# A change to a kernel

A Trainium2 kernel in raw Bass. Each change is traced through the code before it is run; then its result is given, and at the end why.

## The inputs

From the reference program:

~~~python
D_MODEL = 1024
BATCH = 1
SEQ = 256
DEPTH = 2
CHUNK = 64
Q_BLOCK = 128
N_A_LAYERS = DEPTH // 2
N_B_LAYERS = DEPTH - N_A_LAYERS
RWKV_HEAD = 64
RWKV_HEADS = D_MODEL // RWKV_HEAD
DECAY_LORA = 64
ICLR_LORA = 64
GATE_LORA = 160
LNX_EPS = 64e-5
MLA_HEADS = 16
QK_NOPE = 64
QK_ROPE = 32
V_HEAD = 64
Q_LORA = 384
KV_LORA = 256
ROPE_THETA = 10000.0
NEG_INF = -1e30
D_FF = 2816
CONV_W = 3
NORM_EPS = 1e-6
ROPE_THETA_2 = 500000.0
ROPE_FRACTION = 4
N_MIXERS = 2
DIFF_HEAD_DIM = 64
DIFF_HEADS = D_MODEL // (2 * DIFF_HEAD_DIM)
DIFF_V_DIM = 2 * DIFF_HEAD_DIM
DSA_HEAD_DIM = 64
DSA_HEADS = D_MODEL // DSA_HEAD_DIM
DSA_Q_RANK = D_MODEL // 4
IDX_HEADS = 8
IDX_DIM = 64
TOPK_MAX = 256
D_FF_2 = 4 * D_MODEL
N_DIFF_LAYERS = (DEPTH + 1) // 2
N_DSA_LAYERS = DEPTH // 2
_drawn_inputs = setup_inputs
def setup_inputs(seed=0):
    out = dict(first_inputs(seed))
    for name, value in second_inputs(seed + 1).items():
        if name != "x":
            out[name + "_2"] = value
    return out
def setup_inputs(seed=0):
    import zlib
    import numpy as np
    out = dict(_drawn_inputs(seed))
    spreads = {}
    factors = {'ffn_conv_b': 4.873,
     'a_w1': 6.473,
     'a_w2': 6.807,
     'norm_mix_2': 4.338,
     'norm_mlp_2': 3.507,
     'diff_q_norm_2': 8.0,
     'diff_k_norm_2': 8.0,
     'diff_lam_q1_2': 4.913,
     'diff_lam_k1_2': 8.0,
     'diff_subln_2': 5.899,
     'dsa_cq_norm_2': 7.153,
     'dsa_q_norm_2': 8.0,
     'dsa_k_norm_2': 8.0}
    for name, (base, spread) in spreads.items():
        noise = np.random.default_rng([zlib.crc32(name.encode()), seed]).standard_normal(out[name].shape)
        drawn = base * np.exp(spread * noise) if base else spread * noise
        out[name] = __import__('jax').numpy.asarray(drawn.astype(out[name].dtype))
    for name, factor in factors.items():
        out[name] = (out[name] * factor).astype(out[name].dtype)
    return out
~~~

## The kernel

This version passes the check below. Parts that the changes do not touch are left out, as marked.

~~~python
from contextlib import ExitStack
import math
import numpy as np
import concourse.bass as bass
from concourse import mybir
F32 = mybir.dt.float32
F32R = mybir.dt.float32r
I32 = mybir.dt.int32
ALU = mybir.AluOpType
ACT = mybir.ActivationFunctionType
AX_X = mybir.AxisListType.X
P = 128
T = 256
NT = T // P
D = 1024
KT = D // P
# ... lines 17 to 20 left out
LORA = 64
GLORA = 160
# ... lines 23 to 39 left out
COLS = [("g0_mix", 8), ("g0_ffn", 8), ("g1_mix", 8), ("g_kv", 8), ("g1_ffn", 8), ("n0_mix", 8),
# ... lines 41 to 45 left out
CONSTS = [("ident", 128), ("eps", 2), ("blk16", 128), ("sel", 30), ("unit16", 16), ("amask", 384),
# ... lines 47 to 56 left out
def program(nc, d, out_d):
    COL, NCOL = offsets(COLS)
# ... lines 59 to 61 left out
    with ctx:
# ... lines 63 to 70 left out
        def sem(name):
            return ctx.enter_context(nc.semaphore(name))
        ps = ctx.enter_context(nc.psum_tensor("ps", [P, 8, 512], F32))
# ... lines 74 to 78 left out
        cols = sb("cols", [P, NCOL])
# ... lines 80 to 95 left out
        hTh = over("hTh", "hT", 0, [P, KT, T])
        def col(name, k):
            return cols[:, COL[name][0] + k:COL[name][0] + k + 1]
        def gcol(name, k):
            return col(name, 0 if name == "sub" else k)
        def colx(name, k):
            return cols[:, bass.ds(COL[name][0] + k, 1)]
# ... lines 103 to 108 left out
        ident = cst("ident")
        def mask(name):
            return masks[:, MASKS.index(name), :].bitcast(I32)
        class Carve:
            def __init__(self, at=0):
                self.at = at
            def __call__(self, n):
                a = self.at
                self.at += n
# ... lines 118 to 123 stand in the diff
        rows_in = sem("rows_in")
        picks_in = sem("picks_in")
        x_in = sem("x_in")
        a_loaded = [sem("a_loaded0"), sem("a_loaded1")]
# ... lines 128 to 144 left out
        ha_rdy = sem("ha_rdy")
# ... lines 146 to 187 left out
        dn = {n: sem("dn_" + n) for n in
              ["hi", "lo",
               "h2", "l2",
# ... lines 191 to 195 left out
        def std(name, n0, n):
            v = kview(name, n)
            return [(0, 4, n, v[:, 0:4, n0:n0 + n]), (4 * n, 4, n, v[:, 4:8, n0:n0 + n])]
        A = []
        a_at = {}
# ... lines 201 to 211 left out
        add("kvd", std("kv_w_down", 0, KV_LORA + QK_ROPE))
# ... lines 213 to 256 left out
        def tbank(name, i):
            if name == "n0":
                return i
            return 4 + (i + {"n2": J["din"][0], "n3": J["sin"][0]}.get(name, 0)) % 4
        TI = {n: i for i, n in enumerate(["n0", "o0", "nf0", "n1", "o1", "nf1", "n2", "o2", "nm0",
# ... lines 262 to 420 left out
        a_kvd, a_qd, a_qu = a_at["kvd"] % 2, a_at["qd"] % 2, [(a_at["qu"] + s) % 2 for s in range(2)]
        MW = [(kvdh, ringA[:, a_kvd, 0:2304], ringAl[:, a_kvd, 0:2304]),
# ... lines 423 to 489 left out
        PE_N = {(u, name): n + 1 for n, (u, name) in enumerate(
            [(u, name) for u, name, _ in ORDER if name != "sx"])}
        EV_N = {}
        for e in "va":
            for n, (u, name, _) in enumerate([o for o in ORDER if o[2] == e]):
# ... lines 495 to 504 left out
        block = ctx.enter_context(nc.Block())
        @block.sync
        def _(sp):
            xd = d["x"].rearrange("(t p) n -> p t n", p=P)
# ... lines 509 to 516 stand in the diff
                    sp.wait_ge(s, v)
                for off, k, n, src in A[i]:
                    dst = ringA[:, i % 2, off:off + k * n].rearrange("p (k n) -> p k n", k=k)
                    sp.dma_start(dst, src).then_inc(a_loaded[i % 2], 16)
            def ffn_loads(w, gate_up):
                n = INST.index(w)
                a0, g0 = a_at[w], G0[w]
                def load_a(ch, par=None):
                    par = ch if par is None else par
                    ap = (a0 + par) % 2
                    if isinstance(ch, int):
                        s, v = a_last[a0 + ch - 2]
                        sp.wait_ge(s, v)
                    else:
                        sp.wait_ge(al_rdy, ch * 2 + (S0[w] - 2))
                    dst = ringA[:, ap, :].rearrange("p (k j n) -> p k j n", k=KT, j=2)
                    if gate_up:
                        wi = d["ffn_w_in%d" % n].rearrange("(k p) m -> p k m", p=P)
                        for j in range(2):
                            sp.dma_start(dst[:, :, j, :], wi[:, :, bass.ds(ch * 256 + j * DFF, 256)]
                                         ).then_inc(a_loaded[ap], 16)
                    else:
                        wi = d["mlp_w1_%d" % (n - 2)].rearrange("(k p) m -> p k m", p=P)
                        dst = ringA[:, ap, :].rearrange("p (k n) -> p k n", k=KT)
                        for j in range(2):
                            sp.dma_start(dst[:, 4 * j:4 * j + 4, :],
                                         wi[:, 4 * j:4 * j + 4, bass.ds(ch * 512, 512)]
                                         ).then_inc(a_loaded[ap], 16)
                def step(ch, par):
                    bp = (g0 + par) % 2
                    if isinstance(ch, int) and ch < 2:
                        if ch == 0:
                            load_a(0)
                            load_a(1)
                            sp.wait_ge(m_rdy, 2 * MI[w])
                    else:
                        load_a(ch, par)
                        sp.wait_ge(bl_rdy, ch * 2 + (2 * g0 - 2))
# ... lines 555 to 559 left out
                    for j in range(2):
                        src = wo[bass.ds((ch * 2 + j) * kk_ * P, kk_ * P), :].rearrange(
                            "(k p) m -> p k m", p=P)
                        sp.dma_start(dst[:, j], src).then_inc(b_loaded[bp], 16)
                    if w == "mlp0" and isinstance(ch, int) and ch == 1:
                        sp.dma_start(s_uq, kview("w_uqi", 1536)).then_inc(uq_in, 16)
                chunk_walk(sp, w, step)
            load_a(0)
            load_a(1)
            for dst, src in [(w2_sb, d["a_w2"]), (a2_sb, d["a_a2"]), (g2a_sb, d["a_g2"][0:P, :]),
# ... lines 570 to 574 left out
                sp.dma_start(dst, src).then_inc(const_in, 16)
            for i in range(2, a_at["ffn0"]):
                load_a(i)
                if i == a_at["w_r"] + 1:
                    sp.wait_ge(job_rdy, J["az"][0] + 4)
                    sp.dma_start(picks, d["picks"]).then_inc(picks_in, 16)
            sp.wait_ge(*EV_N[7, "sx"])
            sp.dma_start(rows[:, 0:4 * D], d["rows"][:, 0:4 * D].to_broadcast([P, 4 * D])
                         ).then_inc(rows_in, 16)
            ffn_loads("ffn0", True)
            load_a(a_at["kvd"])
            load_a(a_at["qd"])
            sp.wait_ge(m_rdy, 2 * (MI["ffn0"] + 1))
            v = kview("kv_w_up", 2048)
            for k in range(2):
                sp.dma_start(kvuf[:, k * 2048:(k + 1) * 2048], v[:, k, :]).then_inc(dn["kvu"], 16)
# ... lines 591 to 599 left out
            for t in range(NT):
                sp.wait_ge(x_done, x_at(7, t))
                sp.dma_start(out_d.rearrange("(t p) n -> p t n", p=P)[:, t, :], x[:, t, :]
                             ).then_inc(out_done, 16)
            sp.wait_ge(out_done, 32)
        @block.tensor
        def _(pe):
            mm = nc.tensor.matmul
            def wait_a(i):
                pe.wait_ge(a_loaded[i % 2], 32 * (i // 2 + 1))
            def turn16(name):
                if name in ("o1", "o3"):
                    pe.wait_ge(pre["ov"], {"o1": 16, "o3": 40}[name])
                for t in range(NT):
                    if name in XN:
                        pe.wait_ge(xn_rdy, 2 * XN[name] + t + 1)
                    for k in range(KT):
                        o = (k % 2) * T + t * P
                        dst = ps[:, tbank(name, k // 2), o:o + P]
                        if name in LATE:
                            if k == 0:
                                pe.wait_ge(x_done, x_at(NI[name] - 1, t, 1 - t))
                            elif t and k == KT // 2:
                                pe.wait_ge(x_done, x_at(NI[name] - 1, t))
                            last = nc.tensor.transpose(dst, x[:, t, k * P:(k + 1) * P], ident)
# ... lines 625 to 636 stand in the diff
            def wait_hT(name):
                pe.wait_ge(hv_rdy, 4 * (TI[name] + 1))
                pe.wait_ge(ha_rdy, 4 * (TI[name] + 1))
            def job_bank(j):
# ... lines 641 to 657 left out
            def split_slot(a, banks, name=None, done=None, between=None):
                n = A[a][0][2]
                for half in range(2):
                    ks = range(4 * half, 4 * half + 4)
                    pe.wait_ge(ah_rdy, 2 * SPLIT[a] + half + 1)
                    def product(t, left, right, start=False, stop=False, ready=None, ks=ks):
                        for k in ks:
                            if ready is not None and name and t == 0 and k % 2 == 0:
                                pe.wait_ge(ready, 4 * TI[name] + k // 2 + 1)
                            ins = mm(ps[:, banks[t], 0:n], left[:, k, t * P:(t + 1) * P],
                                     right[:, half, (k % 4) * n:(k % 4) * n + n],
                                     start=(start and k == 0), stop=(stop and k == KT - 1))
                        return ins
                    if done is m_rdy and half == 1:
                        pe.wait_ge(al_rdy, 2 * SPLIT[a] + half + 1)
                        for t in range(NT):
                            product(t, hTh, Ah)
                            product(t, hTl, Ah)
                            product(t, hTh, Al, stop=True).then_inc(m_rdy, 1)
                        continue
                    if name and half == 0:
                        for k in ks:
                            for t in range(NT):
                                product(t, hTh, Ah, start=True, ready=ha_rdy, ks=[k])
                        pe.wait_ge(al_rdy, 2 * SPLIT[a] + 1)
                        for t in range(NT):
                            product(t, hTh, Al)
                        for t in range(NT):
                            last = product(t, hTl, Ah, ready=hv_rdy)
                    else:
                        for t in range(NT):
                            product(t, hTh, Ah, start=True, ready=ha_rdy)
# ... lines 690 to 692 left out
                        for t in range(NT):
                            last = product(t, hTh, Al, stop=True)
                            if half == 1 and done is not None:
                                last.then_inc(done, 1)
                    if half == 0 or done is None:
                        last.then_inc(a_used, 1)
                    if half == 0 and between is not None:
# ... lines 700 to 710 left out
            def ffn(w, nf):
                n = INST.index(w)
                g0 = G0[w]
                def first_of_all():
                    pe.wait_ge(ah_rdy, S0[w] + 1)
                    pe.wait_ge(al_rdy, S0[w] + 1)
                    for k in range(KT):
                        if k % 2 == 0:
                            pe.wait_ge(ha_rdy, 4 * TI[n_in] + k // 2 + 1)
                        for part in (Ah, Al):
                            for j in range(2):
                                mm(ps[:, j, 0:T], part[:, 0, k * T + j * P:k * T + j * P + P],
                                   hTh[:, k, :], start=(part is Ah and k == 0), stop=False)
# ... lines 724 to 829 left out
            def block_rows(ch):
                pe.wait_ge(picks_in, 16)
                pe.wait_ge(wk["nblk"], ch + 1)
                for b, widths in enumerate(COLUMNS):
                    for w in widths:
                        i = BLK - 1 - w
                        _b, o, _w = REP[i]
                        last = mm(ps[:, b, o - 512 * b:o - 512 * b + H * w],
                                  picks[:, i * P:(i + 1) * P], nblk[:, :, i + 1:BLK],
# ... lines 839 to 846 stand in the diff
            wl = 2 * LORA + GLORA
            j = J["lora"][0]
            b = job_bank(j)
            for i in range(2):
                xi = fm(MIXES[i][1])
                for k in range(KT):
                    if k % 4 == 0:
                        pe.wait_ge(xs_rdy, 2 * i + k // 4 + 1)
                    o = k * wl + i * LORA
# ... lines 856 to 860 left out
            for q, (o0, n) in enumerate([(2 * LORA, P), (2 * LORA + P, GLORA - P)]):
                for k in range(KT):
                    if q == 0 and k % 4 == 0:
                        pe.wait_ge(xs_rdy, 5 + k // 4)
                    o = k * wl + o0
# ... lines 866 to 868 left out
            for s in range(4):
                b = job_bank(J["k"][0] + s)
                for q in range(2):
                    for i, (w, v) in enumerate(((kwh[:, s % 2, :], kxh), (kwh[:, s % 2, :], kxl),
                                                (kwl[s % 2][:, :], kxh))):
                        if q == 0:
                            pe.wait_ge(*((kp["wh"], s + 1), (kp["xl"], 1), (kp["wl"], s + 1))[i])
# ... lines 876 to 920 left out
            for m, src in enumerate((bT, k2)):
                for jj in range(2):
                    b = job_bank(j)
                    for q in range(4):
                        k = 4 * jj + q
                        last = nc.tensor.transpose(ps[:, b, q * P:(q + 1) * P],
                                                   fm(src)[:, k, 0:P], ident)
# ... lines 928 to 1028 left out
            keep(3, 3)
            out_proj(0)
            keep(7, 7)
            turn16("nf0")
            ffn("ffn0", 1)
            def small_turn(b0, src, kts, n):
                pe.wait_ge(pre["tsm"], n)
                for k in range(kts):
                    for t in range(NT):
                        o = (k % 2) * T + t * P
                        last = nc.tensor.transpose(ps[:, b0 + k // 2, o:o + P],
                                                   src[:, t, k * P:(k + 1) * P], ident)
                last.then_inc(dn["turn"], 1)
            def down(i, b0, w, hi, lo, hi_rdy, lo_rdy):
                n0 = 0 if i == 0 else 4 * TI["n1"]
# ... lines 1044 to 1050 stand in the diff
                        pe.wait_ge(dn["lo"], i + 1)
                    for t in range(NT):
                        for k in range(KT):
                            if rdy is not None and t == 0 and k % 2 == 0:
# ... lines 1055 to 1062 stand in the diff
                    if rdy is not None:
                        pe.wait_ge(rdy, n[0] if rdy is dn["tl"] else n[1])
                    for j in range(4):
                        if rdy is None:
                            job_bank(j0 + j)
                        t, o = j % 2, cols_[j // 2]
                        for k in range(len(wh)):
                            last = mm(ps[:, bank(j0 + j), 0:w], left[:, k, t * P:(t + 1) * P],
                                      right[k][:, o:o + w],
                                      start=(right is wh and left is hi and k == 0),
                                      stop=(right is wl and k == len(wh) - 1))
                        if right is wl:
                            last.then_inc(job_rdy, 1)
            def heads_turn(s0, n, src, h0):
                for s in range(s0, s0 + n):
                    if s >= 4:
                        pe.wait_ge(dn["kto"], s - 3)
                    for i in range(4):
                        h, t = h0 + 2 * (s - s0) + i // 2, i % 2
                        last = nc.tensor.transpose(ps[0:QD, s % 4, i * P:(i + 1) * P],
                                                   src[:, t, h, :], ident)
                    last.then_inc(dn["kt"], 1)
            def turn_blocks(j0, blocks):
                for jj in range((len(blocks) + 1) // 2):
                    b = job_bank(j0 + jj)
                    for i in range(2 * jj, min(2 * jj + 2, len(blocks))):
                        src, w = blocks[i]
                        for t in range(NT):
                            o = (i % 2) * T + t * P
                            last = nc.tensor.transpose(ps[0:w, b, o:o + P], src(t), ident)
                    last.then_inc(job_rdy, 1)
            def attend(layer, qt, kt, v, dv, softs, values=None):
                _, pr, pT = soft(softs)
# ... lines 1096 to 1106 left out
                def turn(h):
# ... lines 1108 to 1116 left out
                    for i in range(3):
                        last = nc.tensor.transpose(ps[:, b, i * P:(i + 1) * P],
                                                   pr[:, (per * h) % 4, i * P:(i + 1) * P], ident)
# ... lines 1120 to 1135 left out
                for h in range(heads):
                    if diff and h == heads - 2:
                        keep(3, 3)
# ... lines 1139 to 1146 left out
            keep(6, 7)
            turn16("n1")
            down(0, 0, KV_LORA + QK_ROPE, h2h, h2l, dn["h2"], dn["l2"])
            down(1, 2, Q_LORA, hTh, hTl, ha_rdy, hv_rdy)
            pe.wait_ge(dn["hi"], 4)
# ... lines 1152 to 1158 left out
            for s in range(2):
                pe.wait_ge(dn["hi"], 5 + s)
                wh, wl = [[w[:, k * 768:(k + 1) * 768] for k in range(3)]
# ... lines 1162 to 1304 left out
        def _(act):
            chain = [0]
            A_ = nc.scalar.activation
# ... lines 1308 to 1324 left out
            def norm(name):
                n = NI[name]
                for t in range(NT):
                    if n:
                        act.wait_ge(x_done, x_at(n - 1, t))
                    else:
                        act.wait_ge(x_in, 16 * (t + 1))
# ... lines 1332 to 1334 left out
            def late_norm(name):
                for t in range(NT):
                    act.wait_ge(x_done, x_at(NI[name] - 1, t))
                    ins = A_(xn[:, t, :], x[:, t, :], ACT.Square, accum_out=st[:, t:t + 1])
                    if LATE[name] == 0:
                        ins.then_inc(rms_rdy, 1)
                        act.wait_ge(rms_rdy, 2 * NI[name] + t + 1)
                if LATE[name]:
                    link(ins)
                    A_(st[:, 2:4], st[:, 0:2], ACT.Sqrt, bias=eps, scale=1.0 / D).then_inc(rms_rdy, 2)
            def scaled(dst, p, t):
                return A_(dst, p, ACT.Copy, scale=st[:, 4 + t:5 + t])
            def turned(name, gain, gain2=None):
                n = TI[name]
                for k in range(4, 8):
# ... lines 1350 to 1353 left out
                    if gain:
                        A_(hT[:, k, :], src, ACT.Copy, scale=col(gain, k)).then_inc(ha_rdy, 1)
                    else:
                        nc.scalar.copy(hT[:, k, :], src).then_inc(ha_rdy, 1)
# ... lines 1358 to 1375 left out
            def turned_split(name, gain=None):
                n = TI[name]
                for b in range(4):
                    act.wait_ge(tp_rdy, 4 * n + b + 1)
                    if gain is None:
                        last = nc.scalar.copy(hTh[:, 2 * b:2 * b + 2, :].rearrange("p k t -> p (k t)"),
                                              ps[:, tbank(name, b), :])
                    for k in (2 * b, 2 * b + 1) if gain else ():
                        last = A_(hTh[:, k, :], ps[:, tbank(name, b), (k % 2) * T:(k % 2) * T + T],
                                  ACT.Copy, scale=gcol(gain, k))
                    last.then_inc(ha_rdy, 1)
            def round_slot(a, half):
                act.wait_ge(a_loaded[a % 2], 32 * (a // 2 + 1))
# ... lines 1389 to 1393 left out
            def round_a(w, ch, par, half):
                a0, g0 = a_at[w], G0[w]
                ap = (a0 + par) % 2
                act.wait_ge(a_loaded[ap], ch * 16 + (32 * ((a0 + par) // 2 + 1) - 16 * par))
# ... lines 1398 to 1411 left out
            def ffn(w, gelu, then=None):
                g0 = G0[w]
                round_b(w, 0, 0, 0)
                def step(ch, par):
                    last = isinstance(ch, int) and ch == NCH[w] - 1
                    for half in range(2):
# ... lines 1418 to 1420 left out
                        if last and half and then is not None:
                            round_slot(a_at[then], 0)
                        if gelu:
                            act.wait_ge(gc_rdy, n)
                            A_(ge[:, half, :], gc[:, half, :], ACT.Gelu_apprx_tanh
                               ).then_inc(ge_rdy, 1)
                        else:
                            act.wait_ge(f1_rdy, n)
                            act.wait_ge(h_rdy, n + -2)
                            if isinstance(ch, int) and ch + half == 0:
                                A_(rl[:, 0, :].rearrange("p (j t) -> p j t", j=2), ps[:, 0:2, 0:T],
                                   ACT.Relu).then_inc(ge_rdy, 1)
                            else:
                                A_(rl[:, half, :], ps[:, 4 + half, :], ACT.Relu).then_inc(ge_rdy, 1)
# ... lines 1435 to 1444 left out
            def turned_queries(put, qz, gain, n):
                act.wait_ge(pre["gt"], 1)
                act.wait_ge(qz_rdy, n)
                for s in range(4):
                    put(s, *[lambda p, i=i: A_(
                        pairs(qz)[64 * i:64 * i + 64, 2 * s:2 * s + 2, i, :],
                        p[64 * i:64 * i + 64, :].rearrange("p (k t) -> p k t", k=2),
                        ACT.Copy, scale=gain[64 * i:64 * i + 64, :])
# ... lines 1453 to 1457 left out
            def feature_copies(j, dst, parts):
                for s in parts:
# ... lines 1460 to 1465 left out
            def k_round(s):
                a = a_at["w_k"] + s // 2
                act.wait_ge(a_loaded[a % 2], 32 * (a // 2 + 1))
                if s >= 2:
                    act.wait_ge(job_rdy, J["k"][0] + s - 1)
                nc.scalar.copy(by_k(kwh[:, s % 2, :]), k_unit(s)).then_inc(kp["wh"], 1)
# ... lines 1472 to 1478 stand in the diff
            j = J["lora"][0]
            job(j, lambda p: A_(lT[0:LORA, 0:T], p[0:LORA, 0:T], ACT.Tanh),
                lambda p: nc.scalar.copy(lT[0:LORA, T:2 * T], p[0:LORA, T:2 * T]))
            act.wait_ge(xs_rdy, 8)
            nc.scalar.copy(kxh[:, :, :], fm(MIXES[3][1])).then_inc(kp["xh"], 1)
            job(j + 1, lambda p: A_(sigg[:, 0:T], p[:, 0:T], ACT.Sigmoid),
                lambda p: A_(sigg[0:GLORA - P, T:2 * T], p[0:GLORA - P, T:2 * T], ACT.Sigmoid))
# ... lines 1486 to 1490 left out
            A_(cs2[:, :, :, :], cs2[:, :, :, :], ACT.Sin).then_inc(wk["cs"], 1)
            feature_copies(J["k"][0], kT_, [2, 3])
            j = J["wz"][0]
            for dst, bias in ((zs, "w0"), (aT, "a0")):
                for s in range(4):
                    job(j, *[lambda p, q=q: A_(fm(dst)[:, 2 * s + q, :], p[:, q * T:(q + 1) * T],
                                               ACT.Sigmoid, bias=col(bias, 2 * s + q))
# ... lines 1498 to 1501 left out
            A_(kinv[0:H, :], ps[0:H, 0, 0:T], ACT.Sqrt).then_inc(wk["kroot"], 1)
# ... lines 1503 to 1526 left out
            A_(eQ, zs, ACT.Exp).then_inc(wk["exp"], 1)
            act.wait_ge(wk["k2d"], 1)
            A_(eN, Lc, ACT.Exp, scale=-1.0).then_inc(wk["exp"], 1)
# ... lines 1530 to 1532 left out
            A_(AR[:, :, :, 1, :], Lc.rearrange("p (k c t) -> p k c t", c=2, t=P), ACT.Exp
               ).then_inc(wk["exp"], 1)
            A_(cl, cl, ACT.Exp).then_inc(wk["exp"], 1)
# ... lines 1536 to 1578 left out
            turned_split("o0")
# ... lines 1580 to 1585 left out
            turned_split("nf0", "g0_ffn")
            ffn_start("ffn0", 1)
            ffn("ffn0", True)
            prime(ACT.Sqrt)
            def round_m(i, rdy, n):
# ... lines 1591 to 1598 stand in the diff
                diff = layer == 1
                per = 2 if diff else 1
                u0, h0 = 16 * layer, [0, 16, 24][layer]
                def turned_p(h):
# ... lines 1603 to 1605 left out
                def squares(h):
                    act.wait_ge(pre["ov"], h0 + h + 1)
                    for t in range(NT):
                        o = (8 * t + h) * P
                        ins = A_(d_sq[:, o:o + P], xn[:, t, h * P:(h + 1) * P], ACT.Square,
                                 accum_out=st[:, 24 + 8 * t + h:25 + 8 * t + h])
                    return ins
                for u in range(16):
# ... lines 1614 to 1619 left out
                    A_(pr[:, i, 0:P], s_[:, (u0 + u) % 3, 0:P], ACT.Exp, bias=nm[:, 0:1],
                       scale=-1.0, accum_out=sm[:, 0:1])
                    A_(pr[:, i, P:384], s_[:, (u0 + u) % 3, P:384], ACT.Exp, bias=nm[:, 1:2],
                       scale=-1.0, accum_out=sm[:, 1:2]).then_inc(pre["e"], 1)
# ... lines 1624 to 1634 left out
                turned_p(16 // per - 1)
                prime(ACT.Sqrt)
                if diff:
                    for h in range(5, 7):
# ... lines 1639 to 1653 stand in the diff
                scaled(m_down[:, t, :], ps[:, t, 0:288], t).then_inc(dn["out"], 1)
            for k in range(2):
                round_m(2 + k, dn["kvu"], 32)
            root("ckv", st[:, 18:20], st[:, 16:18], KV_LORA, eps)
            def latent(n, b0, dst, gain, kts):
                act.wait_ge(dn["turn"], n)
                for k in range(kts):
                    last = A_(dst[:, k, :], ps[:, b0 + k // 2, (k % 2) * T:(k % 2) * T + T], ACT.Copy,
                              scale=col(gain, k))
# ... lines 1663 to 1667 left out
            round_m(4, a_loaded[a_qu[0]], 32 * (a_at["qu"] // 2 + 1))
            root("cq", st[:, 22:24], st[:, 20:22], Q_LORA, eps)
            j = J["kvu"][0]
            for q in range(4):
                if q == 2:
                    round_m(5, a_loaded[a_qu[1]], 32 * ((a_at["qu"] + 1) // 2 + 1))
# ... lines 1674 to 1695 left out
            turned_split("o1")
# ... lines 1697 to 1701 left out
            turned_split("nf1", "g1_ffn")
# ... lines 1703 to 1706 left out
            turned_split("n2", "n0_mix")
            round_slot(a_at["din"], 1)
            late_norm("n2")
# ... lines 1710 to 1715 left out
            for s in range(5):
# ... lines 1717 to 1722 left out
                elif s == 4:
                    act.wait_ge(pre["src2"], 1)
                    A_(d_lam[:, 2:4], d_lam[:, 0:2], ACT.Exp).then_inc(pre["osd"], 1)
# ... lines 1726 to 1730 left out
                if s == 3:
                    turned_queries(lambda i, *f: diff_turned(1 + i, i, *f), d_QZ, col("dqk", 0), 1)
# ... lines 1733 to 1736 left out
            A_(st[:, 40:56], st[:, 24:40], ACT.Sqrt, bias=eps, scale=0.5 / HD).then_inc(pre["osd"], 1)
            round_slot(a_at["wo2"], 0)
            turned_split("o2", "sub")
# ... lines 1740 to 1763 left out
            aside(1, 3, *[lambda p, k=k: A_(s_cqT[:, k, :], p[:, k * T:(k + 1) * T], ACT.Copy,
                                            scale=col("cq_n", k)) for k in range(2)])
# ... lines 1766 to 1782 left out
            for i in range(IDX_H):
# ... lines 1784 to 1786 left out
                A_(s_ixr[:, i % 2, :], ps[:, i % 3, 0:384], ACT.Relu).then_inc(pre["ixr"], 1)
            round_slot(sin + 3, 1)
            round_slot(sin + 4, 0)
            for t in range(NT):
                last = A_(s_sq[:, 2048 + t * 1024:3072 + t * 1024], s_k[:, t, :], ACT.Square)
            last.then_inc(pre["osq"], 1)
            turned_queries(lambda s, *f: aside(5 + s, s, *f), s_QZ, col("sqk", 0), 2)
# ... lines 1794 to 1799 left out
            turned_split("o3")
# ... lines 1801 to 1803 left out
            turned_split("nm1", "n1_mlp")
            ffn_start("mlp1", 1)
            late_norm("nm1")
            ffn("mlp1", False)
        @block.gpsimd
        def _(pool):
# ... lines 1810 to 1815 left out
            def head_gains():
# ... lines 1817 to 1820 left out
                for i, name in enumerate(("dqk", "sqk")):
                    link(G.tensor_tensor(col(name, 0), col(name, 0), col(name, 1), ALU.mult))
                a = CON["turned"][0]
                for name in ("dqk", "sqk"):
                    ins = G.tensor_scalar(col(name, 0), col(name, 0), con[:, a:a + 1],
# ... lines 1826 to 1839 left out
            for p0, p1 in ((32, 64), (64, P)):
                link(G.memset(sigg[p0:p1, T:2 * T], 0.0))
                last = G.memset(g2b_sb[p0:p1, :], 0.0)
                if p1 == P:
                    last.then_inc(pad_rdy, 1)
                else:
# ... lines 1846 to 1852 stand in the diff
            pool.wait_ge(wk["ops"], 1)
# ... lines 1854 to 1860 stand in the diff
                rest_slot(a_at["wo1"], half)
            pool.wait_ge(x_done, x_at(MI["ffn1"], 1))
            empty_halves(d_QZ, 1)
            pool.wait_ge(x_done, x_at(MI["mlp0"], 1))
# ... lines 1865 to 1872 left out
        def _(dve):
# ... lines 1874 to 1879 left out
            def late_scale(name):
                dve.wait_ge(rms_rdy, 2 * NI[name] + 2)
                if LATE[name]:
                    V.reciprocal(st[:, 4:6], st[:, 2:4]).then_inc(rs_rdy, 1)
                else:
                    link(V.tensor_scalar(st[:, 2:4], st[:, 0:2], 1.0 / D, EPS_NORM, ALU.mult, ALU.add))
                    link(V.reciprocal(st[:, 4:6], st[:, 2:4]))
            def norm(name, tiles=range(NT)):
                for t in () if name in LATE else tiles:
                    dve.wait_ge(rms_rdy, 2 * NI[name] + t + 1)
                    link(V.reciprocal(st[:, 4 + t:5 + t], st[:, 2 + t:3 + t]))
                    V.tensor_scalar(diag[:, t, :], ident, st[:, 4 + t:5 + t], None, ALU.mult
                                    ).then_inc(xn_rdy, 1)
            def turned(name, gain, gain2=None):
                n = TI[name]
                for k in range(4):
                    dve.wait_ge(tp_rdy, 4 * n + k // 2 + 1)
                    src = ps[:, tbank(name, k // 2), (k % 2) * T:(k % 2) * T + T]
                    if gain2:
                        V.tensor_scalar(hT2[:, k, :], src, col(gain2, k), None, ALU.mult)
                    if gain:
                        ins = V.tensor_scalar(hT[:, k, :], src, col(gain, k), None, ALU.mult)
# ... lines 1902 to 1931 left out
            def res_plain(mi, name=None):
                if name:
                    late_scale(name)
# ... lines 1935 to 1945 left out
            def turned_split(name, gain=None):
                n = TI[name]
                for b in range(4):
                    dve.wait_ge(ha_rdy, 4 * n + b + 1)
                    if gain is None:
                        last = V.tensor_tensor(
                            hTl[:, 2 * b:2 * b + 2, :].rearrange("p k t -> p (k t)"),
                            ps[:, tbank(name, b), :],
                            hTh[:, 2 * b:2 * b + 2, :].rearrange("p k t -> p (k t)").bitcast(F32),
                            ALU.subtract)
                    for k in (2 * b, 2 * b + 1) if gain else ():
                        last = V.scalar_tensor_tensor(
                            hTl[:, k, :], ps[:, tbank(name, b), (k % 2) * T:(k % 2) * T + T],
                            gcol(gain, k), hTh[:, k, :].bitcast(F32), ALU.mult, ALU.subtract)
                    last.then_inc(hv_rdy, 1)
# ... lines 1961 to 1976 left out
            def ffn(w, layer=None, then=None):
# ... lines 1978 to 1995 left out
                def step(ch, par):
                    last = isinstance(ch, int) and ch == NCH[w] - 1
                    for half in range(2):
                        if last and half and then is not None:
                            rest_slot(a_at[then], 0)
                        if layer is not None:
# ... lines 2002 to 2009 left out
                        if layer is None:
# ... lines 2011 to 2027 left out
                        if half == 0:
                            rest_b(w, ch, par, 1)
                        elif not last:
                            rest_b(w, ch + 1, 1 - par, 0)
# ... lines 2032 to 2038 stand in the diff
            def shifted(k0, k1):
                V.tensor_scalar(xf[:, k0:k1, 0:1], hT[:, k0:k1, 0:1], -1.0, None, ALU.mult)
                link(V.tensor_tensor(xf[:, k0:k1, 1:T], hT[:, k0:k1, 0:T - 1], hT[:, k0:k1, 1:T],
                                     ALU.subtract))
            def mix(n_, half):
                i, buf = MIXES[n_]
                for k in range(4 * half, 4 * half + 4):
                    last = V.scalar_tensor_tensor(fm(buf)[:, k, :], xf[:, k, :],
                                                  col("mu", 8 * i + k), hT[:, k, :],
                                                  ALU.mult, ALU.add)
                last.then_inc(xs_rdy, 1)
            def k_rest(s):
                dve.wait_ge(kp["wh"], s + 1)
                V.tensor_tensor(by_k(kwl[s % 2][:, :]), k_unit(s),
                                by_k(kwh[:, s % 2, :]).bitcast(F32), ALU.subtract
                                ).then_inc(kp["wl"], 1)
            shifted(0, 4)
            mix(0, 0)
            dve.wait_ge(ha_rdy, 4)
# ... lines 2058 to 2099 left out
            for s in range(4):
# ... lines 2101 to 2103 left out
                for k in (2 * s, 2 * s + 1):
                    ins = V.tensor_scalar(fm(kkb)[:, k, :], fm(kT_)[:, k, :], col("k_k", k), None,
# ... lines 2106 to 2308 left out
            def rest_m(i):
                dve.wait_ge(dn["hi"], i + 1)
                V.tensor_tensor(MW[i][2], MW[i][1], MW[i][0].bitcast(F32), ALU.subtract
                                ).then_inc(dn["lo"], 1)
            res_late(1, "g0_fres")
            rest_m(0)
            def attend(layer, dv, softs, scale, add):
                s_, pr, _ = soft(softs)
# ... lines 2317 to 2340 left out
                for u in range(16):
# ... lines 2342 to 2345 left out
                    for i, (lo, hi) in enumerate(((0, P), (P, 384))):
                        ins = V.tensor_tensor_reduce(
                            s1[:, lo:hi], ps[:, 2 + (u0 + u) % 4, lo:hi], add[:, lo:hi],
                            -scale if scale else st[:, 192 + 16 * i + u:193 + 16 * i + u],
# ... lines 2350 to 2374 left out
            def rms_tiles(name, src, n, at, dst, scale=None):
# ... lines 2376 to 2385 left out
            def rotate(x1, x2, turns, tmp, done=None):
# ... lines 2387 to 2393 left out
                if done is not None:
                    ins.then_inc(done, 1)
                else:
                    link(ins)
# ... lines 2398 to 2404 stand in the diff
                    last = V.scalar_tensor_tensor(
# ... lines 2406 to 2411 stand in the diff
            rms_tiles("ckv", m_down[:, :, 0:KV_LORA], KV_LORA, 16, m_ckvn).then_inc(pre["tsm"], 1)
            rest_m(2)
            def latent(n, b0, hi, lo, gain, kts):
                dve.wait_ge(dn["th"], n)
                for k in range(kts):
                    last = V.scalar_tensor_tensor(
                        lo[:, k, :], ps[:, b0 + k // 2, (k % 2) * T:(k % 2) * T + T], col(gain, k),
                        hi[:, k, :].bitcast(F32), ALU.mult, ALU.subtract)
# ... lines 2420 to 2452 left out
            turned_split("o1")
# ... lines 2454 to 2459 left out
            turned_split("nf1", "g1_ffn")
# ... lines 2461 to 2463 left out
            def heads(src, t=None):
                if t is None:
# ... lines 2466 to 2486 left out
            def rope2(src, h, tmp, gains=None, done=None):
                for t in range(NT):
                    s3 = src[:, t, :].rearrange("p (h n) -> p h n", h=h)
                    if gains is None:
# ... lines 2491 to 2496 left out
            turned_split("n2", "n0_mix")
            late_scale("n2")
# ... lines 2499 to 2643 left out
def kernel(**inputs):
# ... lines 2645 to 2649 left out
    parts = {"g0_mix": g["norm_g"][0, 0], "g0_ffn": g["norm_g"][0, 2], "g1_mix": g["norm_g"][1, 0],
# ... lines 2651 to 2656 left out
    for n, names in (("dqk", ("diff_q_norm_2", "diff_k_norm_2")),
                     ("sqk", ("dsa_q_norm_2", "dsa_k_norm_2"))):
        parts[n] = np.concatenate([np.tile(g[v].reshape(-1), 2) for v in names])
# ... lines 2660 to 2673 left out
        "cols": np.concatenate([tiles(parts[n]) for n, _ in COLS], axis=1),
# ... lines 2675 to 2699 left out
~~~

## The check

Each version is built for the chip and then run in the instruction-level simulator with its race detector on. The run must end, and the outputs must be finite and agree with the reference within bounds. A version can fail by a data race, a semaphore race, a deadlock, NaN or inf, wrong values, a read of memory that it has not written, or a refusal by the build. The simulator fills memory that was never written with NaN and refuses most reads of bytes that still belong to an earlier tile.

## Change 1, to the kernel above

~~~diff
--- before.py
+++ after.py
@@ -118,6 +118,7 @@
                 assert self.at <= NAR, self.at
                 return arena[:, a:a + n]
         con_in = sem("con_in")
+        cols_in = sem("cols_in")
         early_in = sem("early_in")
         kp = {n: sem("kp_" + n) for n in ["wh", "wl", "xh", "xl"]}
         const_in = sem("const_in")
@@ -509,8 +510,9 @@
             sp.dma_start(x[:, 0, :], xd[:, 0, :]).then_inc(x_in, 16)
             sp.dma_start(con[:, 0:EARLY], d["con"][:, 0:EARLY]).then_inc(early_in, 16)
             sp.dma_start(x[:, 1, :], xd[:, 1, :]).then_inc(x_in, 16)
+            sp.dma_start(cols[:, :], d["cols"]).then_inc(cols_in, 16)
+            sp.wait_ge(x_in, 16)
             sp.dma_start(con[:, EARLY:], d["con"][:, EARLY:]).then_inc(con_in, 16)
-            sp.dma_start(cols[:, :], d["cols"]).then_inc(con_in, 16)
             def load_a(i):
                 if i >= 2:
                     s, v = a_last[i - 2]
@@ -625,12 +627,18 @@
                         elif name in NI:
                             last = mm(dst, x[:, t, k * P:(k + 1) * P], diag[:, t, :],
                                       start=True, stop=True)
-                            if t == 0 and k == KT - 1 and name != "n0":
-                                keep(2, 0)
+                            if t == 0 and k == KT - 1:
+                                if name == "n0":
+                                    warm(6)
+                                else:
+                                    keep(2, 0)
                         else:
                             last = nc.tensor.transpose(dst, xn[:, t, k * P:(k + 1) * P], ident)
                         if t == 1 and k % 2:
                             last.then_inc(tp_rdy, 1)
+            def warm(n):
+                for _ in range(n):
+                    mm(ps[:, 7, 0:P], ident, ident, start=True, stop=True)
             def keep(n, b):
                 for _ in range(n):
                     mm(ps[:, b, 0:T], ident, con[:, 0:T], start=True, stop=True)
@@ -839,8 +847,9 @@
                                   start=True, stop=True)
                     last.then_inc(wk["nrep"], 1)
             pe.wait_ge(early_in, 16)
+            warm(6)
             turn16("n0")
-            pe.wait_ge(con_in, 32)
+            pe.wait_ge(con_in, 16)
             keep(10, 7)
             a = a_at["lora"]
             wait_a(a)
@@ -1044,7 +1053,10 @@
                 wh = MW[i][0].rearrange("p (k n) -> p k n", k=KT)
                 wl = MW[i][2].rearrange("p (k n) -> p k n", k=KT)
                 pe.wait_ge(dn["hi"], i + 1)
-                for left, right, rdy in ((hi, wh, hi_rdy), (lo, wh, lo_rdy), (hi, wl, None)):
+                rest, low = (hi, wl, None), (lo, wh, lo_rdy)
+                parts = ((hi, wh, hi_rdy), rest, low) if i == 0 else ((hi, wh, hi_rdy), low, rest)
+                for part in parts:
+                    left, right, rdy = part
                     if rdy is None:
                         if i == 1:
                             small_turn(0, m_ckvn, 2, 1)
@@ -1055,8 +1067,8 @@
                                 pe.wait_ge(rdy, n0 + k // 2 + 1)
                             last = mm(ps[:, b0 + t, 0:w], left[:, k, t * P:(t + 1) * P], right[:, k, :],
                                       start=(right is wh and left is hi and k == 0),
-                                      stop=(rdy is None and k == KT - 1))
-                        if rdy is None:
+                                      stop=(part is parts[2] and k == KT - 1))
+                        if part is parts[2]:
                             last.then_inc(dn["pe"], 1)
             def up(j0, w, cols_, hi, lo, wh, wl, n):
                 for left, right, rdy in ((hi, wh, None), (lo, wh, dn["tl"]), (hi, wl, dn["lo"])):
@@ -1472,7 +1484,7 @@
             act.wait_ge(early_in, 16)
             prime(ACT.Sqrt)
             norm("n0")
-            act.wait_ge(con_in, 32)
+            act.wait_ge(cols_in, 16)
             turned("n0", "g0_mix")
             for s in range(2):
                 k_round(s)
@@ -1591,8 +1603,8 @@
                 act.wait_ge(rdy, n)
                 nc.scalar.copy(MW[i][0], MW[i][1]).then_inc(dn["hi"], 1)
             act.wait_ge(f1_rdy, 2 * (G0["ffn0"] + NCH["ffn0"]))
+            round_m(0, a_loaded[a_kvd], 32 * (a_at["kvd"] // 2 + 1))
             res_root(1)
-            round_m(0, a_loaded[a_kvd], 32 * (a_at["kvd"] // 2 + 1))
             round_m(1, a_loaded[a_qd], 32 * (a_at["qd"] // 2 + 1))
             def attend(layer, softs):
                 s_, pr, pT = soft(softs)
@@ -1639,15 +1651,19 @@
                         ins = squares(h)
                     link(ins)
                     act.wait_ge(pre["sq7"], 1)
-            late_norm("n1")
             for b in range(4):
                 act.wait_ge(tp_rdy, 4 * TI["n1"] + b + 1)
                 for k in (2 * b, 2 * b + 1):
                     last = A_(h2h[:, k, :], ps[:, tbank("n1", b), (k % 2) * T:(k % 2) * T + T],
                               ACT.Copy, scale=col("g_kv", k))
                 last.then_inc(dn["h2"], 1)
-            act.wait_ge(dn["l2"], 4)
-            turned_split("n1", "g1_mix")
+            late_norm("n1")
+            for b in range(4):
+                act.wait_ge(dn["l2"], b + 1)
+                for k in (2 * b, 2 * b + 1):
+                    last = A_(hTh[:, k, :], ps[:, tbank("n1", b), (k % 2) * T:(k % 2) * T + T],
+                              ACT.Copy, scale=col("g1_mix", k))
+                last.then_inc(ha_rdy, 1)
             act.wait_ge(rs_rdy, LATE["n1"])
             for t in range(NT):
                 act.wait_ge(dn["pe"], t + 1)
@@ -1846,7 +1862,7 @@
                     link(last)
             pool.wait_ge(pad_rdy, 1)
             link(G.memset(kinv, 0.0))
-            pool.wait_ge(con_in, 32)
+            pool.wait_ge(con_in, 16)
             G.tensor_copy(X.rearrange("p c h n -> p (c h) n"), bc(cst("unit16"), 1, 2 * H)
                           ).then_inc(wk["clean"], 1)
             pool.wait_ge(wk["clean"], 1)
@@ -1854,7 +1870,7 @@
             G.memset(xn[:, 1, :], 0.0).then_inc(st_zero, 1)
             pool.wait_ge(st_zero, 1)
             pool.wait_ge(wk["cs"], 1)
-            pool.wait_ge(con_in, 32)
+            pool.wait_ge(cols_in, 16)
             pool.wait_ge(const_in, 16 * 8)
             head_gains()
             for half in range(2):
@@ -2032,7 +2048,7 @@
                 chunk_walk(dve, w, step)
             dve.wait_ge(early_in, 16)
             norm("n0")
-            dve.wait_ge(con_in, 32)
+            dve.wait_ge(cols_in, 16)
             turned("n0", "g0_mix")
             dve.wait_ge(hv_rdy, 4)
             xf = fm(xx)
@@ -2398,7 +2414,6 @@
             def quarters(buf, h, n):
                 return [buf[:, i * h * n:(i + 1) * h * n].rearrange("p (h n) -> p h n", h=h)
                         for i in range(4)]
-            late_scale("n1")
             for b in range(4):
                 dve.wait_ge(dn["h2"], b + 1)
                 for k in (2 * b, 2 * b + 1):
@@ -2406,6 +2421,7 @@
                         h2l[:, k, :], ps[:, tbank("n1", b), (k % 2) * T:(k % 2) * T + T],
                         col("g_kv", k), h2h[:, k, :].bitcast(F32), ALU.mult, ALU.subtract)
                 last.then_inc(dn["l2"], 1)
+            late_scale("n1")
             turned_split("n1", "g1_mix")
             rest_m(1)
             dve.wait_ge(dn["out"], 2)
~~~

### Trace

1. The hunks, in order.
- (a) New semaphore `cols_in`.
- (b) SP: the `cols` DMA now increments `cols_in` and is issued before the late `con` DMA; `sp.wait_ge(x_in, 16)` is added in front of that DMA. `con_in` now totals 16.
- (c) PE: `warm(n)` multiplies `ident` by `ident` into `ps[:, 7, 0:128]`; it is called inside `turn16("n0")` at t=0, k=7.
- (d) PE: `warm(6)` runs before `turn16("n0")`; the `con_in` wait drops to 16.
- (e, f) `down`: for i=0 the order becomes hi·wh, hi·wl, lo·wh; `stop` and `dn["pe"]` follow `parts[2]`.
- (g, k, l, m) Waits: ACT and DVE wait `cols_in` 16. Pool waits `con_in` 16, then `cols_in` 16.
- (h) ACT: `round_m(0)` precedes `res_root(1)`.
- (i) ACT: `late_norm("n1")` follows the `h2h` loop; the `hTh` loop is inlined and waits `dn["l2"]` b+1 per bank.
- (n, o) DVE: `late_scale("n1")` follows the `h2l` loop.

2. Counts for (a, b). `con_in` gets one DMA, 16; `cols_in` gets one, 16. No printed wait still asks for 32, so nothing waits on a total that cannot arrive. Each semaphore has a single DMA, so 16 means everything has landed, as the Trainium skill's DMA page states.

The SP wait `x_in >= 16` has both x DMAs in flight on one semaphore, and the skill warns that mixed completions can fill such a count. Does that matter here? SP reads nothing of `x` behind it until the output stores, which wait `x_done`; the wait only delays the late `con` DMA and what SP issues after it. If the increments mix, the `con` DMA starts earlier or later and writes a disjoint buffer. ACT's `act.wait_ge(x_in, 16 * (t + 1))` already uses the count at t=0, with both DMAs issued on the same queue. The new wait repeats that count in a place with no data behind it. Both x DMAs are issued before it, so it cannot hang.

3. Who loses the late `con` wait? PE keeps it before `keep(10, 7)`, which reads `con[:, 0:256]`. Pool keeps it before `cst("unit16")`; `head_gains`, which reads `con[:, a:a+1]`, stands later on Pool and has the new `cols_in` wait for `col(...)`. ACT and DVE now wait only `cols_in`. Their next printed reads are `turned` (cols `g0_mix`), `shifted` (hT), `mix` (cols `mu`) and `k_round` (ringA), none of which touches late `con`. ACT's `eps` and DVE's `ident` for `diag` were already used by `norm("n0")` under `early_in`. ACT's `job(j, ...)` waits for PE results that follow PE's `con_in` wait, so anything after it is ordered through PE. DVE's lines 2058 to 2099 are left out; a late `con` read there before any PE wait would be exposed. No printed line shows one.

4. `warm`. Operands: `ident` is SBUF fp32, the output is 512 bytes of bank 7 on 128 partitions, and start/stop are both set. `keep` uses the same form. The reads follow `pe.wait_ge(early_in, 16)`. Does bank 7 have a reader or another writer then? `tbank("n0", i)` is i, banks 0 to 3; `keep(10, 7)` follows on PE, whose matmuls complete in program order. No ACT or DVE access to bank 7 is printed before then. Inside `turn16`, `warm` fires at t=0 only, while `last.then_inc(tp_rdy, 1)` fires at t=1, and `warm` does not assign `last`. `warm` is defined before the first call runs. Closed.

5. `down`, i=0 (KVd, banks 0 and 1). First part: `start` at k=0 for each t, waiting `dn["h2"]` 1 to 4. Second part: rdy None, i is not 1 so there is no `small_turn`; it waits `dn["lo"]` 1. Third part: waits `dn["l2"]` 1 to 4 at t=0, `stop` at k=7, `dn["pe"]` incremented once per t. ACT's `dn["pe"]` t+1 therefore still follows the last product. The tuples `rest` and `low` are single objects, so `part is parts[2]` matches exactly one part. For i=1, `parts[2]` is `rest`, the old order. Each bank gets one start and all 24 products. `dn["lo"]` 1 comes from `rest_m(0)`, which DVE runs before its n1 work. No cycle.

6. `round_m(0)` earlier. It waits `a_loaded[a_kvd]`; SP loads that slot after the ffn0 loads, under `a_last`, before its own `m_rdy` wait, so the load does not need `res_root(1)`. `rest_m(0)` still follows `dn["hi"]` 1. Is `kvdh` free? Its placement is left out. The wait in front, `act.wait_ge(f1_rdy, 2 * (G0["ffn0"] + NCH["ffn0"]))`, covers every gate/up product of ffn0, hence the readers of `hTh`, `Ah` and `Al`. An overlay on operands of the second product would escape it; no printed line shows such an overlay. `dn["hi"]` still counts 0, then 1.

7. ACT n1 loops and PSUM. The n1 banks are 4 to 7. ACT writes `h2h` from bank 4+b after `tp_rdy`; DVE reads bank 4+b after `dn["h2"]` b+1; ACT rereads it after `dn["l2"]` b+1; DVE's `turned_split` rereads it after `ha_rdy`. Trip b=0: ACT may read bank 4 for `hTh` while DVE reads bank 5 for `h2l`; these are different banks, which the skill's PSUM page says run clean. Trip b=3: ACT waits `l2` 4, so bank 7 is free of DVE. DVE's `turned_split` at b=0 waits `ha_rdy`, which follows ACT's read of bank 4. No bank has two readers at once. PE meanwhile writes banks 0 to 3 in `down`.

8. SBUF in that block. `hTh` was already written while PE might read `h2h` and `h2l`, so they must be separate for `down(0)`. `hTh` readers of ffn0 ended by `f1_rdy`. The dropped `tp_rdy` waits were met in the `h2h` loop. The inlined gain is `col("g1_mix", k)`, the same as `gcol`.

9. Does moving `late_norm("n1")` lose an `x_done` wait before `h2h` is written? Yes: at b=0 `tp_rdy` only implies part of tile 1's residual, because PE waits for the rest at k=4. DVE may still be in `res_late(1, ...)`. That touches `x`, which `h2h` writes do not name. A scratch overlay with `h2h` is not printed. The tile-1 squares still wait `x_at(NI - 1, t)` inside `late_norm`.

10. Cycle check. ACT: h2 ×4, then `late_norm` (needs `x_done`), then `l2`. DVE: `res_late`, h2l ×4 on `h2`, then `late_scale` on `rms_rdy`, then `turned_split` on `ha_rdy`. Had ACT waited `l2` before `late_norm`, that would still resolve; neither side waits on something the other does afterwards. `scaled` reads `st[:, 4+t]` after `rs_rdy`. PE's `small_turn` needs `tsm`, which follows `dn["out"]`, which follows `down(0)`. Closed.

11. Forecast. No printed line gives a fault. The riskiest new access is ACT's reread of the n1 banks while DVE still forms `h2l`, closed by `act.wait_ge(dn["l2"], b + 1)`. What remains open is unprinted overlays (`kvdh`, `h2h`) and DVE's early `con` reads, so a race is the main alternative. The version is expected to pass.

Verdict before the run: it passes the check (chance of passing: 77 in 100).

### Result

The version failed with a semaphore race.

~~~text
SemaphoreRace: SP (I-98) waits for semaphore $110 x_in >= 16, which can be met by SP (I-93) (incremented it to 16) and also by SP (I-95) (incremented it to 32): on hardware the wait may pass after either.
~~~

## Why change 1 failed

Another version passed the same check. Against the failing version:

~~~diff
--- before.py
+++ after.py
@@ -511,7 +511,7 @@
             sp.dma_start(con[:, 0:EARLY], d["con"][:, 0:EARLY]).then_inc(early_in, 16)
             sp.dma_start(x[:, 1, :], xd[:, 1, :]).then_inc(x_in, 16)
             sp.dma_start(cols[:, :], d["cols"]).then_inc(cols_in, 16)
-            sp.wait_ge(x_in, 16)
+            sp.wait_ge(early_in, 16)
             sp.dma_start(con[:, EARLY:], d["con"][:, EARLY:]).then_inc(con_in, 16)
             def load_a(i):
                 if i >= 2:
~~~

SP issues two DMAs on one semaphore, `sp.dma_start(x[:, 0, :], ...)` and `sp.dma_start(x[:, 1, :], ...)`, each `.then_inc(x_in, 16)`. Change 1 adds `sp.wait_ge(x_in, 16)` behind both. The message gives I-93 bringing `x_in` to 16 and I-95 bringing it to 32, with I-98 as the wait; the first two are likely these DMAs in that order. SP waits for nothing between the two issues, so their increments can mix, and 16 does not name the first DMA.

The deciding rule is in the message and in the Trainium skill's DMA page: with two DMAs in flight on one semaphore, a wait may pass on the later one's increments.

The repair waits on `early_in`, which one DMA alone raises to 16. That cures this wait.

On a chip the early pass would harm nothing here: the wait only delays the load of `con[:, EARLY:]` and what SP issues after it, and SP's only later reads of `x`, the output stores, wait `x_done`. ACT's `act.wait_ge(x_in, 16 * (t + 1))` at t = 0 does guard a read of `x`, but it stands behind `act.wait_ge(early_in, 16)`, and SP issued that DMA after the one for `x[:, 0, :]` on the same queue. That wait stands in both versions and the check did not report it in the version that passed; no chip run exists.

The trace in hindsight. Step 2 failed. It saw that "the skill warns that mixed completions can fill such a count", then closed on "SP reads nothing of `x` behind it". That answers whether data is harmed; the check can also fail a wait that either of two increments can meet, harm or not. It then leaned on ACT's wait in the passing kernel, "The new wait repeats that count", which is no proof: ACT's wait stands behind `act.wait_ge(early_in, 16)`, while the new wait sits on SP after both issues with nothing waited for, so either could meet it. The step had the count in hand, two DMAs of 16 on `x_in`, neither ordered after the other's completion, ahead of a wait for 16, and did not take that as a fault in itself.

The opening of step 2 relied on single-DMA ownership for `con_in` and `cols_in`, but excused its absence for `x_in`. Step 11 therefore said that no printed line gives a fault and named the PSUM reread as the riskiest access, while the fault was the added wait, which is printed.

To carry over. When a change adds a wait on a DMA semaphore, count every DMA on it that may be in flight at that point. A threshold below their total can be met by more than one of them, unless the waiting engine already knows that the increments it counts have landed, or the increments it does not count are ordered after the wait or after the increments it counts, and this check can refuse that even where the wait guards no data.
